# MLA query-rotation evacuation: the waits around bank 0, and an earlier schedule for the odd MLA heads

A Trainium2 kernel in raw Bass, reviewed for correctness before it was run.

## The reference

~~~python
import jax, jax.numpy as jnp
from jax import lax
import numpy as np
D_MODEL = 2048
BATCH = 1
SEQ = 512
DEPTH = 2
MIX_WIDTH = D_MODEL
EPS = 1e-6
BLOCK = 128
NEG = -1e30
SWA_WIDTH = MIX_WIDTH // 2
SWA_HEAD_DIM = 64
SWA_Q_HEADS = SWA_WIDTH // SWA_HEAD_DIM
SWA_KV_HEADS = 2
SWA_GROUP = SWA_Q_HEADS // SWA_KV_HEADS
WINDOW = 128
MLA_WIDTH = MIX_WIDTH - SWA_WIDTH
MLA_V_DIM = 128
MLA_HEADS = MLA_WIDTH // MLA_V_DIM
MLA_NOPE_DIM = 128
MLA_ROPE_DIM = 64
MLA_QK_DIM = MLA_NOPE_DIM + MLA_ROPE_DIM
Q_LORA_RANK = 384
KV_LORA_RANK = 256
ROPE_THETA = 10000.0
A_Q = SWA_Q_HEADS * SWA_HEAD_DIM
A_KV = SWA_KV_HEADS * SWA_HEAD_DIM
A_GATE = SWA_WIDTH
B_GATE = MLA_WIDTH
IN_WIDTH = A_Q + 2 * A_KV + A_GATE + Q_LORA_RANK + KV_LORA_RANK + MLA_ROPE_DIM + B_GATE
SPLIT_POINTS = (
    A_Q,
    A_Q + A_KV,
    A_Q + 2 * A_KV,
    A_Q + 2 * A_KV + A_GATE,
    A_Q + 2 * A_KV + A_GATE + Q_LORA_RANK,
    A_Q + 2 * A_KV + A_GATE + Q_LORA_RANK + KV_LORA_RANK,
    A_Q + 2 * A_KV + A_GATE + Q_LORA_RANK + KV_LORA_RANK + MLA_ROPE_DIM,
)
def rmsnorm(x, g):
    xf = x.astype(jnp.float32)
    y = xf * lax.rsqrt(jnp.mean(xf * xf, axis=-1, keepdims=True) + EPS) * g.astype(jnp.float32)
    return y.astype(x.dtype)
def rope(x, cos, sin):
    half = x.shape[-1] // 2
    x1, x2 = x[..., :half], x[..., half:]
    cos = cos.astype(x.dtype)
    sin = sin.astype(x.dtype)
    return jnp.concatenate([x1 * cos - x2 * sin, x2 * cos + x1 * sin], axis=-1)
def swa_attention(q, k, v, sinks):
    b, s = q.shape[0], q.shape[1]
    nb = s // BLOCK
    qb = q.reshape(b, nb, BLOCK, SWA_KV_HEADS, SWA_GROUP, SWA_HEAD_DIM)
    pad = ((0, 0), (BLOCK, 0), (0, 0), (0, 0))
    kp = jnp.pad(k, pad).reshape(b, nb + 1, BLOCK, SWA_KV_HEADS, SWA_HEAD_DIM)
    vp = jnp.pad(v, pad).reshape(b, nb + 1, BLOCK, SWA_KV_HEADS, SWA_HEAD_DIM)
    kk = jnp.concatenate([kp[:, :-1], kp[:, 1:]], axis=2)
    vv = jnp.concatenate([vp[:, :-1], vp[:, 1:]], axis=2)
    scores = jnp.einsum('bnqhgd,bnkhd->bnhgqk', qb, kk).astype(jnp.float32) * (SWA_HEAD_DIM ** -0.5)
    qi = jnp.arange(BLOCK)[:, None]
    ki = jnp.arange(2 * BLOCK)[None, :]
    delta = BLOCK + qi - ki
    key_pos = (jnp.arange(nb)[:, None] - 1) * BLOCK + jnp.arange(2 * BLOCK)[None, :]
    valid = ((delta >= 0) & (delta < WINDOW))[None] & (key_pos >= 0)[:, None, :]
    slopes = jnp.exp2(-8.0 * jnp.arange(1, SWA_Q_HEADS + 1, dtype=jnp.float32) / SWA_Q_HEADS)
    slopes = slopes.reshape(SWA_KV_HEADS, SWA_GROUP)
    alibi = -slopes[:, :, None, None] * delta.astype(jnp.float32)[None, None]
    scores = jnp.where(valid[None, :, None, None], scores + alibi, NEG)
    sink = sinks.astype(jnp.float32).reshape(SWA_KV_HEADS, SWA_GROUP, 1, 1)
    sink = jnp.broadcast_to(sink, scores.shape[:-1] + (1,))
    probs = jax.nn.softmax(jnp.concatenate([scores, sink], axis=-1), axis=-1)[..., :-1]
    out = jnp.einsum('bnhgqk,bnkhd->bnqhgd', probs.astype(v.dtype), vv)
    return out.reshape(b, s, SWA_WIDTH)
def mla_attention(c_q, c_kv, k_rope, q_a_g, kv_a_g, w_q_b, w_kv_b, cos, sin):
    b, s = c_q.shape[0], c_q.shape[1]
    q = (rmsnorm(c_q, q_a_g) @ w_q_b).reshape(b, s, MLA_HEADS, MLA_QK_DIM)
    q_nope = q[..., :MLA_NOPE_DIM]
    q_rope = rope(q[..., MLA_NOPE_DIM:], cos[:, None, :], sin[:, None, :])
    kv = (rmsnorm(c_kv, kv_a_g) @ w_kv_b).reshape(b, s, MLA_HEADS, MLA_NOPE_DIM + MLA_V_DIM)
    k_nope = kv[..., :MLA_NOPE_DIM]
    v = kv[..., MLA_NOPE_DIM:]
    k_r = rope(k_rope, cos, sin)
    nb = s // BLOCK
    qn_b = q_nope.reshape(b, nb, BLOCK, MLA_HEADS, MLA_NOPE_DIM).transpose(1, 0, 2, 3, 4)
    qr_b = q_rope.reshape(b, nb, BLOCK, MLA_HEADS, MLA_ROPE_DIM).transpose(1, 0, 2, 3, 4)
    key_pos = jnp.arange(s)
    scale = MLA_QK_DIM ** -0.5
    def one_block(args):
        qn, qr, i = args
        sc = (jnp.einsum('bqhd,bkhd->bhqk', qn, k_nope)
              + jnp.einsum('bqhd,bkd->bhqk', qr, k_r)).astype(jnp.float32) * scale
        q_pos = i * BLOCK + jnp.arange(BLOCK)
        mask = key_pos[None, :] <= q_pos[:, None]
        p = jax.nn.softmax(jnp.where(mask, sc, NEG), axis=-1)
        return jnp.einsum('bhqk,bkhd->bqhd', p.astype(v.dtype), v)
    out = lax.map(one_block, (qn_b, qr_b, jnp.arange(nb)))
    return out.transpose(1, 0, 2, 3, 4).reshape(b, s, MLA_WIDTH)
def first_inputs(seed: int = 0) -> dict:
    key = jax.random.key(seed)
    ks = jax.random.split(key, 11)
    f32 = jnp.float32
    x = jax.random.normal(ks[0], (BATCH, SEQ, D_MODEL), f32)
    attn_norm_g = 1.0 + 0.02 * jax.random.normal(ks[1], (DEPTH, D_MODEL), f32)
    w_in = jax.random.normal(ks[2], (DEPTH, D_MODEL, IN_WIDTH), f32) * D_MODEL ** -0.5
    swa_sinks = 0.5 * jax.random.normal(ks[3], (DEPTH, SWA_Q_HEADS), f32)
    q_a_norm_g = 1.0 + 0.02 * jax.random.normal(ks[4], (DEPTH, Q_LORA_RANK), f32)
    kv_a_norm_g = 1.0 + 0.02 * jax.random.normal(ks[5], (DEPTH, KV_LORA_RANK), f32)
    w_q_b = jax.random.normal(ks[6], (DEPTH, Q_LORA_RANK, MLA_HEADS * MLA_QK_DIM), f32) * Q_LORA_RANK ** -0.5
    w_kv_b = jax.random.normal(ks[7], (DEPTH, KV_LORA_RANK, MLA_HEADS * (MLA_NOPE_DIM + MLA_V_DIM)), f32) * KV_LORA_RANK ** -0.5
    w_out = jax.random.normal(ks[8], (DEPTH, MIX_WIDTH, D_MODEL), f32) * MIX_WIDTH ** -0.5
    final_norm_g = 1.0 + 0.02 * jax.random.normal(ks[9], (D_MODEL,), f32)
    return {"x": x, "attn_norm_g": attn_norm_g, "w_in": w_in, "swa_sinks": swa_sinks,
            "q_a_norm_g": q_a_norm_g, "kv_a_norm_g": kv_a_norm_g, "w_q_b": w_q_b,
            "w_kv_b": w_kv_b, "w_out": w_out, "final_norm_g": final_norm_g}
def first_block(x, attn_norm_g, w_in, swa_sinks, q_a_norm_g, kv_a_norm_g, w_q_b, w_kv_b, w_out, final_norm_g):
    b, s = x.shape[0], x.shape[1]
    pos = jnp.arange(s, dtype=jnp.float32)
    inv_freq = ROPE_THETA ** (-jnp.arange(0, MLA_ROPE_DIM, 2, dtype=jnp.float32) / MLA_ROPE_DIM)
    ang = pos[:, None] * inv_freq[None, :]
    cos, sin = jnp.cos(ang), jnp.sin(ang)
    for l in range(DEPTH):
        h = rmsnorm(x, attn_norm_g[l])
        proj = h @ w_in[l]
        qa, ka, va, ga, cq, ckv, kr, gb = jnp.split(proj, SPLIT_POINTS, axis=-1)
        ya = swa_attention(qa.reshape(b, s, SWA_Q_HEADS, SWA_HEAD_DIM),
                           ka.reshape(b, s, SWA_KV_HEADS, SWA_HEAD_DIM),
                           va.reshape(b, s, SWA_KV_HEADS, SWA_HEAD_DIM),
                           swa_sinks[l]) * jax.nn.silu(ga)
        yb = mla_attention(cq, ckv, kr, q_a_norm_g[l], kv_a_norm_g[l], w_q_b[l], w_kv_b[l],
                           cos, sin) * jax.nn.silu(gb)
        x = x + jnp.concatenate([ya, yb], axis=-1) @ w_out[l]
    return rmsnorm(x, final_norm_g)
DEPTH_2 = 1
N_META = 16
SB_HEADS = 8
SB_HEAD_DIM = D_MODEL // 16
SB_WIDTH = SB_HEADS * SB_HEAD_DIM
POOL_WINDOWS = (2, 4, 8, 16)
POOL_GROUPS = len(POOL_WINDOWS)
POOL_WIDTH = D_MODEL // 2
POOL_GROUP_DIM = POOL_WIDTH // POOL_GROUPS
Q_BLOCK = 128
RMS_EPS = 1e-6
IN_SIZES = (SB_WIDTH, SB_WIDTH, SB_WIDTH, SB_WIDTH, POOL_WIDTH, POOL_WIDTH, D_MODEL, D_MODEL)
IN_COLS = sum(IN_SIZES)
def rmsnorm_2(x, gain):
    xf = x.astype(jnp.float32)
    y = xf * lax.rsqrt(jnp.mean(xf * xf, axis=-1, keepdims=True) + RMS_EPS)
    return (y * gain.astype(jnp.float32)).astype(x.dtype)
def stick_breaking_block(q_blk, k_pre, v_pre, q0):
    nq = q_blk.shape[1]
    nk = k_pre.shape[1]
    z = jnp.einsum('bqhd,bkhd->bhqk', q_blk.astype(jnp.float32), k_pre.astype(jnp.float32)) * (SB_HEAD_DIM ** -0.5)
    qpos = q0 + jnp.arange(nq)
    kpos = jnp.arange(nk)
    causal = kpos[None, :] < qpos[:, None]
    log_1m_beta = jnp.where(causal, jax.nn.log_sigmoid(-z), 0.0)
    between = lax.cumsum(log_1m_beta, axis=3, reverse=True) - log_1m_beta
    a = jnp.where(causal, jnp.exp(jax.nn.log_sigmoid(z) + between), 0.0)
    o = jnp.einsum('bhqk,bkhd->bqhd', a, v_pre.astype(jnp.float32))
    return o
def stick_breaking_attention(q, k, v):
    L = q.shape[1]
    bounds = [(0, N_META)] + [(s, min(s + Q_BLOCK, L)) for s in range(N_META, L, Q_BLOCK)]
    outs = [stick_breaking_block(q[:, s:e], k[:, :e], v[:, :e], s) for (s, e) in bounds]
    return jnp.concatenate(outs, axis=1)
def multiscale_pool(u):
    L = u.shape[1]
    wmax = max(POOL_WINDOWS)
    c = jnp.cumsum(jnp.pad(u, ((0, 0), (wmax, 0), (0, 0))), axis=1)
    steps = jnp.arange(1, L + 1, dtype=jnp.float32)[None, :, None]
    outs = []
    for g, w in enumerate(POOL_WINDOWS):
        sl = slice(g * POOL_GROUP_DIM, (g + 1) * POOL_GROUP_DIM)
        win_sum = c[:, wmax:, sl] - c[:, wmax - w:wmax - w + L, sl]
        cnt = jnp.minimum(steps, float(w))
        outs.append(win_sum / cnt - u[:, :, sl])
    return jnp.stack(outs, axis=2)
def hybrid_layer(x, gain, w_in, pool_w, pool_scale, w_attn_up, w_pool_up, w_out):
    B, L, _ = x.shape
    h = rmsnorm_2(x, gain)
    zin = h @ w_in.astype(h.dtype)
    cuts = np.cumsum(IN_SIZES)[:-1].tolist()
    q, k, v, g_attn, u, g_pool, m_attn, m_pool = jnp.split(zin, cuts, axis=-1)
    q = q.reshape(B, L, SB_HEADS, SB_HEAD_DIM)
    k = k.reshape(B, L, SB_HEADS, SB_HEAD_DIM)
    v = v.reshape(B, L, SB_HEADS, SB_HEAD_DIM)
    o_attn = stick_breaking_attention(q, k, v).reshape(B, L, SB_WIDTH)
    o_attn = (o_attn * jax.nn.silu(g_attn.astype(jnp.float32))).astype(x.dtype)
    y_attn = o_attn @ w_attn_up.astype(x.dtype)
    pooled = multiscale_pool(u.astype(jnp.float32))
    mixed = jnp.einsum('blgc,gcd->blgd', pooled, pool_w.astype(jnp.float32)).reshape(B, L, POOL_WIDTH)
    o_pool = (mixed * pool_scale.astype(jnp.float32) * jax.nn.silu(g_pool.astype(jnp.float32))).astype(x.dtype)
    y_pool = o_pool @ w_pool_up.astype(x.dtype)
    merged = jax.nn.sigmoid(m_attn) * y_attn + jax.nn.sigmoid(m_pool) * y_pool
    return x + merged @ w_out.astype(x.dtype)
def second_inputs(seed: int = 0) -> dict:
    key = jax.random.key(seed)
    ks = jax.random.split(key, 10)
    f32 = jnp.float32
    x = jax.random.normal(ks[0], (BATCH, SEQ, D_MODEL), f32)
    meta_tokens = jax.random.normal(ks[1], (N_META, D_MODEL), f32)
    norm_gain = 1.0 + 0.02 * jax.random.normal(ks[2], (DEPTH_2, D_MODEL), f32)
    w_in = jax.random.normal(ks[3], (DEPTH_2, D_MODEL, IN_COLS), f32) * D_MODEL ** -0.5
    pool_w = jax.random.normal(ks[4], (DEPTH_2, POOL_GROUPS, POOL_GROUP_DIM, POOL_GROUP_DIM), f32) * POOL_GROUP_DIM ** -0.5
    pool_scale = 1.0 + 0.1 * jax.random.normal(ks[5], (DEPTH_2, POOL_WIDTH), f32)
    w_attn_up = jax.random.normal(ks[6], (DEPTH_2, SB_WIDTH, D_MODEL), f32) * SB_WIDTH ** -0.5
    w_pool_up = jax.random.normal(ks[7], (DEPTH_2, POOL_WIDTH, D_MODEL), f32) * POOL_WIDTH ** -0.5
    w_out = jax.random.normal(ks[8], (DEPTH_2, D_MODEL, D_MODEL), f32) * D_MODEL ** -0.5
    final_gain = 1.0 + 0.02 * jax.random.normal(ks[9], (D_MODEL,), f32)
    return {"x": x, "meta_tokens": meta_tokens, "norm_gain": norm_gain, "w_in": w_in,
            "pool_w": pool_w, "pool_scale": pool_scale, "w_attn_up": w_attn_up,
            "w_pool_up": w_pool_up, "w_out": w_out, "final_gain": final_gain}
def second_block(x, meta_tokens, norm_gain, w_in, pool_w, pool_scale, w_attn_up, w_pool_up, w_out, final_gain):
    B = x.shape[0]
    meta = jnp.broadcast_to(meta_tokens.astype(x.dtype)[None], (B, N_META, x.shape[2]))
    hs = jnp.concatenate([meta, x], axis=1)
    for layer in range(DEPTH_2):
        hs = hybrid_layer(hs, norm_gain[layer], w_in[layer], pool_w[layer], pool_scale[layer],
                          w_attn_up[layer], w_pool_up[layer], w_out[layer])
    return rmsnorm_2(hs, final_gain)[:, N_META:]
def setup_inputs(seed=0):
    out = dict(first_inputs(seed))
    for name, value in second_inputs(seed + 1).items():
        if name != "x":
            out[name + "_2"] = value
    return out
def reference(
    x, attn_norm_g, w_in, swa_sinks, q_a_norm_g, kv_a_norm_g, w_q_b, w_kv_b, w_out,
    final_norm_g, meta_tokens_2, norm_gain_2, w_in_2, pool_w_2, pool_scale_2, w_attn_up_2,
    w_pool_up_2, w_out_2, final_gain_2,
):
    x = first_block(
        x, attn_norm_g, w_in, swa_sinks, q_a_norm_g, kv_a_norm_g, w_q_b, w_kv_b, w_out,
        final_norm_g,
    )
    return second_block(
        x, meta_tokens_2, norm_gain_2, w_in_2, pool_w_2, pool_scale_2, w_attn_up_2, w_pool_up_2,
        w_out_2, final_gain_2,
    )
_drawn_inputs = setup_inputs
def setup_inputs(seed=0):
    import zlib
    import numpy as np
    out = dict(_drawn_inputs(seed))
    spreads = {}
    factors = {'attn_norm_g': 6.916,
     'swa_sinks': 3.745,
     'q_a_norm_g': 8.0,
     'kv_a_norm_g': 8.0,
     'meta_tokens_2': 4.388,
     'norm_gain_2': 5.622,
     'final_gain_2': 2.845}
    for name, (base, spread) in spreads.items():
        noise = np.random.default_rng([zlib.crc32(name.encode()), seed]).standard_normal(out[name].shape)
        drawn = base * np.exp(spread * noise) if base else spread * noise
        out[name] = __import__('jax').numpy.asarray(drawn.astype(out[name].dtype))
    for name, factor in factors.items():
        out[name] = (out[name] * factor).astype(out[name].dtype)
    return out
~~~

## The kernel before

This version passed the check below.

Parts that the change does not touch are left out, as marked.

~~~python
from contextlib import ExitStack
import concourse.bass as bass
from concourse import mybir
import numpy as np
P = 128
D = 2048
T = 512
KT = D // P
NB = T // P
META = 16
TM = T + META
SWA_GROUPS = 4
MLA_HEADS = 8
ROPE = 64
SB_HEADS = 8
POOL_WINDOWS = (2, 4, 8, 16)
EPS = 1e-6
RAW = 2
RING = 3
LO_BY_DVE = 8
ROPE_GAP = 2
MASKED = -1e30
SWA_SCALE = 64.0 ** -0.5
MLA_SCALE = 192.0 ** -0.5
SB_SCALE = 128.0 ** -0.5
C_KA, C_GA, C_CQ, C_CKV, C_KR, C_GB = 1024, 1280, 2304, 2688, 2944, 3008
C2_U, C2_GP, C2_MA, C2_MP = 4096, 5120, 6144, 8192
ALU = mybir.AluOpType
ACT = mybir.ActivationFunctionType
F32 = mybir.dt.float32
F32R = mybir.dt.float32r
AX_X = mybir.AxisListType.X
SCORE_AT = {"swa": (0, 128, 384, 640), "mla": (0, 128, 384, 768), "sb": (0, 144, 416, 816)}
PT_AT = {"swa": (0, 256, 512, 768), "mla": (0, 512, 896, 1152), "sb": (0, 512, 896, 1152)}
PT_COLS = {"swa": 896, "mla": 1280, "sb": 1280}
SB_COLS = 1344
MLA_ORDER = ((3,), (2,), (1, 0))
EARLY_READS = {"mla0": range(5), "mla1": range(2), "swa": (0,), "sb": (0, 1, 2)}
def plan_groups():
    groups = []
    def group(kind, l, i, ktiles, outs, **more):
        groups.append({**dict(kind=kind, l=l, i=i, chunks=[ktiles[a:a + 2] for a in range(0, len(ktiles), 2)],
                              outs=outs, banks=(0, 1, 2, 3)), **more})
    full = list(range(KT))
    for l in range(2):
        group("cq", l, 0, full, ["cq0", "cq1", "cq2", "kr"])
        group("ckv", l, 0, full, ["ckv0", "ckv1", "k", "v"])
        for i in range(SWA_GROUPS):
            group("swa", l, i, full, ["q0", "q1", "g0", "g1"])
        for i in range(2):
            group("gb", l, i, full, ["g0", "g1", "g2", "g3"])
        for h in range(0, MLA_HEADS, 2):
            group("mla0", l, h // 2, [], ["qr both", "qn", "kn", "v both, half the tokens", "v, other half"],
                  banks=(0, 1, 2, 3, 0))
            group("mla1", l, h // 2, [], ["qn", "kn"], banks=(2, 3))
        for i in range(4):
            group("wo", l, i, full, ["x0", "x1", "x2", "x3"])
    for h in range(SB_HEADS):
        group("sb", 2, h, full, ["q", "k", "v", "g"])
    for i in range(4):
        group("pool", 2, i, full, ["u0", "u1", "g0", "g1"])
    for i in range(8):
        group("mix", 2, i, full, ["a0", "a1", "p0", "p1"])
        group("up", 2, i, list(range(8)), ["a0", "a1", "p0", "p1"])
    for i in range(4):
        group("wo", 2, i, full, ["x0", "x1", "x2", "x3"])
    return groups
def plan_steps():
# ... lines 69 to 75 left out
    def later(gap, *step):
        rank = {"values": 1, "hi": 2, "output": 2, "read": 3, "mla_norm": 4, "gate_log": 5, "x_rest": 6}.get(step[0], 0)
        waiting.append((slot[0] + gap, rank, number[0], step))
        number[0] += 1
    def product(n, a, m, first, last):
        kind = groups[n]["kind"]
        steps.append(("mm", n, a, m, first, last))
        if last and m in EARLY_READS.get(kind, ()):
            if kind in ("mla0", "mla1"):
                if m < 3:
                    steps.append(("hi", n, m))
                else:
                    later(5 - m, "hi", n, m)
                if kind == "mla0" and m == 0:
                    later(ROPE_GAP, "rotate", n)
            lag = {3: 3, 4: 2}.get(m) if kind == "mla0" else None
            if lag is None:
                steps.append(("read", n, m))
# ... lines 94 to 96 left out
        for item in sorted(w for w in waiting if w[0] <= slot[0]):
            steps.append(item[3])
            waiting.remove(item)
    def head(kind, l, h, e, gaps):
        j = len(heads)
        heads.append(dict(kind=kind, l=l, h=h, e=e, j=j))
# ... lines 103 to 123 left out
    for n, g in enumerate(groups):
        kind, l, i = g["kind"], g["l"], g["i"]
        if kind == "cq" or (kind == "sb" and i == 0):
            later(27 if n == 0 else 12, "sum_x", l)
            later(30 if n == 0 else 16, "spread_x", l, 0)
            if l == 2:
                later(18, "spread_x", l, 1)
        if kind in ("mla0", "mla1"):
            queries, others = {"mla0": ((0, 1), (2, 3, 4)), "mla1": ((0,), (1,))}[kind]
            a = chunk(n, "q_b", [0, 1])
            for m in queries:
# ... lines 135 to 141 left out
        else:
            last = len(g["chunks"]) - 1
            for c, kts in enumerate(g["chunks"]):
                a = chunk(n, kind, kts)
                for m in range(4):
                    product(n, a, m, c == 0, c == last)
                if kind in ("sb", "pool"):
                    steps.append(("meta", n, a, c))
                if kind == "gb" and i == 1 and c == 3:
# ... lines 151 to 153 left out
                if kind == "wo" and c == 5:
                    steps.append(("x_fetch", n))
                if c == 4 and ((kind == "pool" and i > 0) or (kind == "mix" and i == 0)):
                    t = i - 1 if kind == "pool" else 3
                    a = chunk(n, "pool_w", [t])
                    steps.append(("pool_mix", a, t))
        if kind not in ("mla0", "mla1"):
            steps.append(("evac", n))
        if kind == "wo":
            for mm in range(4):
                if n < len(groups) - 1:
                    later(2 * mm + 1, "x_rest", n, mm)
                else:
                    steps.append(("x_rest", n, mm))
        if kind == "cq":
            later(9, "norm_latent", l, 0)
            later(17, "spread_latent", l, 0)
        if kind == "ckv":
            later(8, "norm_latent", l, 1)
            later(14, "spread_latent", l, 1)
            later(22, "swa_values", l)
        if kind == "swa":
            later(2, "q_split", n)
            for k in range(4):
                at = (1, 9, 16, 23)[k]
                turn = at + (6 if k == 0 else 5)
                head("swa", l, 2 * i + k // 2, k % 2, [(at, "swa_scores"), (at + 2, "swa_norm"), (turn, "transpose"),
                                                       (turn + 2, "values")])
        if kind == "mla0":
            head("mla", l, 2 * i, 0, [(1, "mla_scores"), (1, "mla_norm"), (4, "transpose"), (7, "values"),
                                      (10, "output")])
        if kind == "mla1":
            head("mla", l, 2 * i + 1, 0, [(4, "mla_scores"), (4, "mla_norm"), (7, "transpose"),
                                          (8 if i < 3 else 10, "values"), (12, "output")])
        if kind in ("sb", "pool"):
            later(3, "meta_fold", n)
        if kind == "sb":
            later(4, "meta_kv", n)
            head("sb", 2, i, 0, [(3, "sb_values"), (6, "sb_scores"), (8, "sb_scores2"), (12, "sb_scan"),
                                 (15, "sb_exp"), (20, "transpose"), (22, "transpose2"), (25, "values")])
        if kind == "pool":
            later(4, "pool", n)
        if kind in ("swa", "gb", "sb", "pool", "mix"):
            at = (5, 8, 11) if kind == "swa" else (2, 4, 6)
            for k in range(4 if kind == "gb" and i == 1 else 1):
                if kind == "gb" and i == 1:
                    at = ((4, 7, 9), (11, 13, 15), (22, 28, 30), (32, 38, 40))[k]
                for gap, name in zip(at, ("gate_log", "gate_min", "gate_mul")):
                    later(gap, name, n, k)
    assert not waiting
    steps.append(("finish",))
    ordered, due = [], []
    for at, step in enumerate(steps):
        ordered.append(step)
        c = step[2] if step[0] in ("mm", "meta") else step[1] if step[0] == "pool_mix" else None
        if c is not None:
            behind = [s for s in steps[at + 1:at + 60] if s[0] in ("mm", "meta") and s[2] == c]
            if not behind and c + RING < len(chunks):
                due.append(("load", c + RING))
        if due and steps[at + 1][0] not in ("hi", "read"):
            ordered.append(due.pop())
    return ordered, chunks, heads
def hybrid_program(nc, a, out):
# ... lines 217 to 244 left out
    for h in heads:
        h["score0"], h["turn0"], h["y0"] = banks_scored, banks_turned, ys
        banks_scored += {"swa": 2, "mla": 3, "sb": 3}[h["kind"]]
        banks_turned += {"swa": 2, "mla": 3, "sb": 4}[h["kind"]]
        ys += 0 if h["kind"] == "swa" and h["e"] == 0 else 1
    first_sb = next(h["j"] for h in heads if h["kind"] == "sb")
    y_count = {(h["kind"], h["l"], h["h"]): h["y0"] + 1 for h in heads}
    x_scr = [nc.dram_tensor(f"x_scr{l}", (D, T), F32, kind="Internal").ap() for l in range(2)]
    latent_scr = nc.dram_tensor("latent_scr", (2, P, 13 * T), F32, kind="Internal").ap()
    merged_scr = nc.dram_tensor("merged_scr", (KT, P, 2 * T), F32, kind="Internal").ap()
    with ExitStack() as ctx:
        def sb(name, shape, dt=F32):
            return ctx.enter_context(nc.sbuf_tensor(name, shape, dt))
        def sem(name):
            return ctx.enter_context(nc.semaphore(name))
# ... lines 260 to 294 left out
        bank = [ctx.enter_context(nc.psum_tensor(f"bank{i}", [P, T], F32)) for i in range(4)]
        work = [ctx.enter_context(nc.psum_tensor(f"work{i}", [P, T], F32)) for i in range(3)]
        o_bank = ctx.enter_context(nc.psum_tensor("o_bank", [P, T], F32))
        G_ATTN = (0, 16)
        G_NORM2, G_FINAL1, G_FINAL2, G_BOTH = 32, 48, 64, 80
        G_LATENT = ((96, 99), (101, 104))
        G_POOL = 106
# ... lines 302 to 317 left out
            if m < 3:
                return (None, qn_mla(0), kn_mla(0))[m]
            return v_mla(g["i"])[:, :, 2 * (m - 3):2 * (m - 3) + 2, :].rearrange("p s b c -> p s (b c)")
        y_flat = mixed[:, 8:16, :, :].rearrange("p k s t -> p (k s t)")
        kr_new = y_flat[:, 5 * 2 * T:5 * 2 * T + 3 * T].rearrange("p (n t) -> p n t", n=3)
        k_swa = y_flat[:, 2048:4096].rearrange("p (e s t) -> p e s t", e=2, s=2)
        v_swa = y_flat[:, 0:1536].rearrange("p (s b c) -> p s b c", s=2, b=NB)
        k_sb = y_flat[:, 0:2 * TM].rearrange("p (s t) -> p s t", s=2)
        q_sb = y_flat[:, 1056:2080].rearrange("p (s t) -> p s t", s=2)
        v_sb = y_flat[:, 2080:3104].rearrange("p (s b c) -> p s b c", s=2, b=NB)
        vm_sb, ptm_sb = y_flat[:, 3104:3232], y_flat[:, 3232:3744]
        merged = pt[:, :, :].rearrange("p s t -> p (s t)")[:, 0:2048].rearrange("p (k s t) -> p k s t", k=2, s=2)
        pooled = merged
        def x_slot(m):
            return (probs, probs2)[m % 4 // 2][:, T * (m % 2):T * (m % 2) + T]
        meta_root = gate[:, 1, 0:META]
        causal, strict = gate[:, 0, 0:P], gate[:, 0, P:2 * P]
        meta = gate[:, 0, 2 * P:2 * P + KT * META].rearrange("p (k t) -> p k t", k=KT)
        def gate_views(gi, part):
            kind = groups[gi]["kind"]
            if kind == "sb":
                return [(gate[:, 0:1, :], tmp[:, 0:1, :])]
            if kind == "gb" and groups[gi]["i"] == 1:
                return [(buf[:, part:part + 1, :], (acc, acc2, sq, r_x)[part][:, :].unsqueeze(1))]
            if kind in ("mix", "gb"):
                return [(buf[:, 2 * k:2 * k + 2, :], mix_gate(k)) for k in range(2)]
            return [(gate[:, :, :], tmp[:, :, :])]
        def rotated_before(gi):
            return 4 * groups[gi]["l"] + groups[gi]["i"]
        def mix_gate(k):
            return (probs, probs2)[k][:, 0:2 * T].rearrange("p (k t) -> p k t", k=2)
        raw_landed = [sem(f"raw_landed{i}") for i in range(RAW)]
        hi_ready = sem("hi_ready")
        lo_ready = sem("lo_ready")
        mm_done = sem("mm_done")
        bank_free = sem("bank_free")
        tile_ready = sem("tile_ready")
        meta_read = sem("meta_read")
        folded = sem("folded")
        fold_read = sem("fold_read")
        scores_read = sem("scores_read")
        scored = sem("scored")
        probs_ready = sem("probs_ready")
        turned = sem("turned")
        pt_hi = sem("pt_hi")
        pt_lo = sem("pt_lo")
        pv_done = sem("pv_done")
        sin_done = sem("sin_done")
        queries_rotated = sem("queries_rotated")
        y_done = sem("y_done")
        y_hi = sem("y_hi")
        v_turned = sem("v_turned")
        v_ready = sem("v_ready")
        sum_in = sem("sum_in")
        sum_out = sem("sum_out")
# ... lines 373 to 389 left out
        gate_out = sem("gate_out")
        mla_hi = sem("mla_hi")
        meta_kv_ready = sem("meta_kv_ready")
        const_ready = sem("const_ready")
# ... lines 394 to 410 left out
        def turn_banks(kind, name):
            return {"swa": (0, 1), "mla": (0, 1, 2), "sb": (0, 1) if name == "transpose" else (2,)}[kind]
        LATENTS = 13 * T
        const_loads = [(a["ident"], ident[:, :]), (a["ones"], ones[:, :]),
# ... lines 415 to 419 left out
        N_CONST = len(const_loads)
# ... lines 421 to 425 left out
        def pieces(c):
# ... lines 427 to 458 left out
            if what == "sb":
                w = a["w_in_2"][0]
                return [((128 * m, 128 * m + 128), rows(w, 1024 * m + 128 * i, 128)) for m in range(4)]
            if what == "pool":
                w = a["w_in_2"][0]
                return [((0, 256), rows(w, C2_U + 256 * i, 256)), ((256, 512), rows(w, C2_GP + 256 * i, 256))]
# ... lines 465 to 488 left out
        def _(sp):
# ... lines 490 to 506 left out
            for step in steps:
# ... lines 508 to 515 left out
                elif step[0] == "x_fetch":
                    g = groups[step[1]]
                    l, i = g["l"], g["i"]
                    if i == 0 and l < 2:
                        sp.wait_ge(y_done, y_count["mla", l, MLA_HEADS - 1])
                    elif i == 0:
                        sp.wait_ge(tile_ready, tile("up", 2, 7, 3) + 1)
# ... lines 523 to 542 left out
        def _(act):
# ... lines 544 to 617 left out
            for step in steps:
# ... lines 619 to 655 left out
                elif name == "hi":
# ... lines 657 to 659 left out
                    act.wait_ge(mm_done, tile_done[gi, m])
                    if g["kind"] == "mla0" and m == 0:
                        for p0 in range(0, P, 32):
                            q0 = p0 ^ 32
                            ins = act.activation(probs2[p0:p0 + 32, T:2 * T], src[q0:q0 + 32, :], ACT.Copy)
                    else:
                        ins = act.activation(mla_dst(g, m)[:, 0], src[:, :], ACT.Copy)
                    ins.then_inc(mla_hi, 1)
                elif name in ("gate_log", "gate_min"):
                    gates(step[1], step[2], name == "gate_min")
                elif name == "swa_scores":
# ... lines 671 to 679 left out
                    act.activation(stat[:, 3, :], stat[:, 1, :], ACT.Exp,
                                   bias=sinks[:, h["l"], head_no:head_no + 1]).then_inc(from_act, 1)
                elif name == "mla_scores":
                    for blocks in MLA_ORDER:
                        asked()
                        for i in blocks:
                            at, w = SCORE_AT["mla"][i], P * (i + 1)
                            ins = act.activation(probs[:, at:at + w], score_bank("mla", i), ACT.Exp,
                                                 bias=stat[:, 1, i:i + 1], scale=MLA_SCALE,
                                                 accum_out=stat[:, 2, i:i + 1])
# ... lines 690 to 708 left out
                        act.wait_ge(turned, h["turn0"] + 4)
                        act.activation(ptm_sb[32:32 + META, :], o_bank[0:META, :], ACT.Copy)
                        act.activation(ptm_sb[0:META, :], o_bank[0:META, :], ACT.Copy).then_inc(pt_hi, 1)
        @block.gpsimd
        def _(pool):
            def weight_lo(c):
                pool.wait_ge(hi_ready, c + 1)
                nk, w = n_k(c), width(c)
                raw = w_raw[:, c % RAW, 0:nk, 0:w]
                hi = w_hi[:, c % RING, 0:nk, 0:w].bitcast(F32)
                lo = w_lo[:, c % RING, 0:nk, 0:w]
                if chunks[c][1] == "swa":
                    raw = raw.rearrange("p k (x a j c) -> p (k x) a j c", x=2, a=2, j=2)
                    hi = hi.rearrange("p k (x j a c) -> p (k x) a j c", x=2, a=2, j=2)
                    lo = lo.rearrange("p k (x j a c) -> p (k x) a j c", x=2, a=2, j=2)
                    nc.gpsimd.tensor_tensor(lo[:, :, 0], raw[:, :, 0], hi[:, :, 0], ALU.subtract)
                    raw, hi, lo = raw[:, :, 1], hi[:, :, 1], lo[:, :, 1]
                nc.gpsimd.tensor_tensor(lo, raw, hi, ALU.subtract).then_inc(lo_ready, 1)
            pool.wait_ge(lo_ready, LO_BY_DVE)
            outputs = 0
            for step in steps:
                name = step[0]
                if name == "load" and step[1] >= LO_BY_DVE:
                    weight_lo(step[1])
                elif name == "hi" and groups[step[1]]["kind"] == "mla0" and step[2] == 0:
                    g = groups[step[1]]
                    swapped = probs2[:, T:2 * T]
                    pool.wait_ge(mla_hi, 28 * g["l"] + 7 * g["i"] + 1)
                    nc.gpsimd.tensor_tensor(swapped, swapped, sin[:, :], ALU.mult).then_inc(sin_done, 1)
                elif name == "output":
                    h = heads[step[1]]
                    y = mixed[:, 8 + h["h"]]
                    outputs += 1
                    pool.wait_ge(y_hi, outputs)
                    nc.gpsimd.tensor_tensor(y[:, 1], tmp[:, 0, :], y[:, 0].bitcast(F32), ALU.subtract
                                            ).then_inc(y_done, 1)
        @block.tensor
        def _(pe):
            sums, metas, folds = [0], [0], [0]
            def three(dst, lhs, rhs, start, stop, skip=False):
                pe.matmul(dst, lhs[0], rhs[0], start=start, stop=False, skip_group_check=skip)
                pe.matmul(dst, lhs[0], rhs[1], start=False, stop=False, skip_group_check=skip)
                return pe.matmul(dst, lhs[1], rhs[0], start=False, stop=stop, skip_group_check=skip)
            def partition_sum(src, n):
                pe.wait_ge(sum_in, sums[0] + 1)
                if sums[0] > 0:
                    pe.wait_ge(sum_read, sums[0])
                pe.matmul(work[1][:, 0:n], ones[:, :], src, start=True, stop=True).then_inc(sum_out, 1)
                sums[0] += 1
            def token_sums(dst, src, first=True, last=True):
                for b in range(NB):
                    ins = pe.matmul(dst[:, 2 * b:2 * b + 2], src[:, b * P:(b + 1) * P], ones[:, 0:2],
                                    start=first and b == 0, stop=last, skip_group_check=True)
                return ins
            def sums_wanted():
# ... lines 764 to 766 left out
            def wait_operands(gi, m, kt):
# ... lines 768 to 773 left out
                if (kind == "cq" and l > 0) or (kind == "sb" and i == 0):
                    pe.wait_ge(tile_ready, tile("wo", l - 1, kt // 4, kt % 4) + 1)
                if kind == "mla0" and kt == 0 and i == 0:
                    pe.wait_ge(lat_fetched, 16 * (l + 1))
                if kind == "wo" and l < 2 and i == 0:
                    pe.wait_ge(y_done, y_count["swa", l, kt] if kt < 8 else y_count["mla", l, kt - 8])
                if kind == "up" and i == 0 and kt == 0:
                    pe.wait_ge(y_done, ys)
                    pe.wait_ge(pool_done, 4)
                if kind == "wo" and l == 2 and i == 0:
                    if kt < 14:
                        pe.wait_ge(merged_back[kt // 2], 16)
                    else:
                        pe.wait_ge(tile_ready, tile("up", 2, 7, 3) + 1)
            def very_first_product():
                pe.wait_ge(hi_ready, 1)
                for kt in range(2):
                    pe.wait_ge(x_hi, kt + 1)
                    pe.matmul(bank[0][:, :], w_hi[:, 0, kt, 0:P], act_in[:, kt, 0, :], start=kt == 0, stop=False)
                pe.wait_ge(lo_ready, 1)
                for kt in range(2):
                    pe.matmul(bank[0][:, :], w_lo[:, 0, kt, 0:P], act_in[:, kt, 0, :], start=False, stop=False)
                for kt in range(2):
                    pe.wait_ge(x_read, kt + 1)
                    ins = pe.matmul(bank[0][:, :], w_hi[:, 0, kt, 0:P], act_in[:, kt, 1, :], start=False, stop=False)
                ins.then_inc(mm_done, 1)
            def product(gi, c, m, first, last):
                g = groups[gi]
                kind, l, i = g["kind"], g["l"], g["i"]
                what, kts = chunks[c][1:]
                if c == 0 and m == 0:
                    very_first_product()
                    return
                if first and bank_before[gi, m] is not None:
                    pe.wait_ge(bank_free, bank_before[gi, m] + 1)
                pe.wait_ge(lo_ready, c + 1)
                hi, lo = w_hi[:, c % RING], w_lo[:, c % RING]
                for kk, kt in enumerate(kts):
                    wait_operands(gi, m, kt)
                    start, stop = first and kk == 0, last and kk == len(kts) - 1
                    if kind == "mla0" and m >= 3:
                        x = latent(3 + kt)
                        for b in range(2):
                            tokens = slice((2 * (m - 3) + b) * P, (2 * (m - 3) + b + 1) * P)
                            ins = three(bank[g["banks"][m]][:, 256 * b:256 * b + 256], (x[:, 0, tokens], x[:, 1, tokens]),
                                        (hi[:, kk, 128:384], lo[:, kk, 128:384]),
                                        start and b == 0, stop and b == 1, skip=True)
                        continue
                    if kind in ("mla0", "mla1"):
                        cols = (128, 256) if kind == "mla0" and m == 0 else (0, 128)
                        x = latent(kt if what == "q_b" else 3 + kt)
                    else:
                        cols = (128 * m, 128 * m + 128)
                        if kind == "up":
                            x = mixed[:, kt + 8 * (m // 2)]
                        elif kind == "wo" and l < 2:
                            x = mixed[:, kt]
                        else:
                            x = act_in[:, kt]
                    ins = three(bank[g["banks"][m]][:, :],
                                (hi[:, kk, cols[0]:cols[1]], lo[:, kk, cols[0]:cols[1]]),
                                (x[:, 0, :], x[:, 1, :]), start, stop)
                ins.then_inc(mm_done, 1)
            def meta_product(gi, c, first, last):
                if first and metas[0] > 0:
                    pe.wait_ge(meta_read, metas[0])
                elif first:
                    pe.wait_ge(pt_lo, heads[first_sb]["turn0"])
                c0 = 128 if groups[gi]["kind"] == "sb" else 0
                cols = slice(c0, c0 + 256)
                for kk, kt in enumerate(chunks[c][2]):
                    x = meta_in[:, kt, :, :].rearrange("p s t -> p (s t)")
                    pe.matmul(work[0][0:2 * META, 0:256], x, w_hi[:, c % RING, kk, cols],
                              start=first and kk == 0, stop=False, skip_group_check=True)
                    ins = pe.matmul(work[0][0:META, 0:256], x[:, 0:META], w_lo[:, c % RING, kk, cols],
                                    start=False, stop=last and kk == 1, skip_group_check=True)
                ins.then_inc(mm_done, 1)
                metas[0] += last
            def after_mla(h):
                return h["kind"] == "mla" and heads[h["j"] - 1]["kind"] == "mla"
            def y_before(g):
                return heads[first_sb + g["i"]]["y0"] if g["kind"] == "sb" else ys
# ... lines 856 to 859 left out
            for step in steps:
# ... lines 861 to 908 left out
                elif name == "swa_scores":
# ... lines 910 to 914 left out
                    for i in range(NB):
# ... lines 916 to 921 left out
                        if i % 2:
                            ins.then_inc(scored, 1)
                elif name in ("mla_scores", "sb_scores", "sb_scores2"):
                    h = heads[step[1]]
                    sbk = name != "mla_scores"
                    scores_free(h)
                    if sbk:
# ... lines 929 to 931 left out
                    else:
                        pe.wait_ge(tile_ready, tile("mla0", h["l"], h["h"] // 2, 2) + 1)
                        pe.wait_ge(queries_rotated, rotated_before(group_at["mla0", h["l"], h["h"] // 2]) + 1)
                    if sbk:
                        pe.wait_ge(v_ready, 2 + h["h"] + 1)
                        pe.wait_ge(meta_kv_ready, h["h"] + 1)
                    if name == "sb_scores2":
                        pe.wait_ge(scores_read, h["h"] + 1)
                    for i in {"mla_scores": range(NB)[::-1], "sb_scores": range(3), "sb_scores2": (3,)}[name]:
                        w = (i + 1) * P
                        dst = score_bank(h["kind"], i)
# ... lines 943 to 973 left out
                elif name in ("transpose", "transpose2"):
# ... lines 975 to 993 left out
                    if name == "transpose2":
# ... lines 995 to 998 left out
                        ins.then_inc(turned, 1)
                elif name == "values":
                    h = heads[step[1]]
                    kind, l = h["kind"], h["l"]
                    pe.wait_ge(pt_lo, h["turn0"] + {"swa": 2, "mla": 3, "sb": 4}[kind])
                    if h["y0"] and h["e"] == 0:
                        pe.wait_ge(y_done, h["y0"])
                    if kind == "swa":
                        pe.wait_ge(v_ready, l + 1)
                    if kind == "mla":
                        pe.wait_ge(tile_ready, tile("mla0", l, h["h"] // 2, 4) + 1)
                    if kind == "sb":
                        pe.wait_ge(v_ready, 2 + h["h"] + 1)
                        pe.matmul(o_bank[:, :], vm_sb, ptm_sb, start=True, stop=False, skip_group_check=True)
                    for j in range(NB):
                        at = PT_AT[kind][j]
                        w = (min(2, NB - j) if kind == "swa" else NB - j) * P
                        if kind == "swa":
                            v = v_swa[:, :, j, 64 * h["e"]:64 * h["e"] + 128]
                        elif kind == "mla":
                            v = v_mla(h["h"] // 2)[:, :, j, P * (h["h"] % 2):P * (h["h"] % 2) + P]
                        else:
# ... lines 1021 to 1050 left out
        def _(v):
            seq, got, sums, metas, vts, gates, his = [0], [0], [0], [0], [0], [0], [0]
            def link(ins):
                ins.then_inc(v_seq, 1)
# ... lines 1055 to 1089 left out
            def head_rows(e):
                return slice(64 * e, 64 * e + 64)
            def full(gi, m):
                v.wait_ge(mm_done, tile_done[gi, m])
            def rotate(swapped, c):
                link(v.tensor_tensor(swapped, swapped, sin[:, :], ALU.mult))
                link(v.tensor_tensor(c, c, swapped, ALU.add))
            def gate_answer():
                gates[0] += 1
                v.wait_ge(gate_out, gates[0])
            def add_square(first, dst, k_sq):
                v.wait_ge(x_squared, k_sq + 1)
                if first:
                    v.tensor_copy(dst, sq[:, :]).then_inc(x_sq, 1)
                else:
# ... lines 1105 to 1111 left out
            def evac_x(gi, g):
# ... lines 1113 to 1122 left out
                for mm in range(4):
                    m, kx = 4 * i + mm, KT * l + 4 * i + mm
                    if l < 2 and kx >= 4:
                        v.wait_ge(x_saved[m % 4], 16 * (kx // 4))
                    full(gi, mm)
                    new = buf[:, mm, :] if l < 2 else x_plain[:, m, :]
                    v.tensor_tensor(new, bank[mm][:, :], x_slot(m), ALU.add).then_inc(x_new, 1)
# ... lines 1130 to 1147 left out
            def evac(gi):
# ... lines 1149 to 1153 left out
                def scaled(m, dst):
                    full(gi, m)
                    v.tensor_tensor(dst, bank[m][:, :], r_x[:, :], ALU.mult).then_inc(bank_free, 1)
                def bank_read(m):
# ... lines 1158 to 1209 left out
                elif kind == "sb":
# ... lines 1211 to 1215 left out
                    return
                elif kind == "pool":
                    for m in range(2):
                        scaled(m, (probs, probs2)[m][:, META:TM])
                    for m in range(2):
                        scaled(2 + m, gate[:, m, :])
                    bank_read(3)
                    signal(gate_in)
                    read_meta(gi)
                elif kind == "mix":
                    for m in range(4):
                        scaled(m, buf[:, m, :])
                    bank_read(3)
                    signal(gate_in)
                elif kind == "up":
                    if i > 0:
                        v.wait_ge(merged_saved, 16 * i)
                    for m in range(4):
                        full(gi, m)
                        s = mix_gate(m // 2)[:, m % 2, :]
                        v.tensor_tensor(s, bank[m][:, :], s, ALU.mult).then_inc(bank_free, 1)
                    bank_read(3)
                    for m in range(2):
                        cols = slice(T * m, T * m + T)
                        link(v.tensor_tensor(probs[:, cols], probs[:, cols], probs2[:, cols], ALU.add))
                        link(split(act_in[:, 14 + m] if i == 7 else merged[:, m], probs[:, cols]))
                for m in range(4):
                    signal(tile_ready)
            def read_mla(gi, m):
                g = groups[gi]
                src, dst = bank[g["banks"][m]], mla_dst(g, m)
                his[0] += 1
                v.wait_ge(mla_hi, his[0])
                if g["kind"] == "mla0" and m == 0:
                    v.tensor_tensor(probs2[:, 0:T], src[:, :], cos[:, :], ALU.mult).then_inc(bank_free, 1)
                    v.wait_ge(bank_free, tile_no[gi, m] + 1)
                else:
                    v.tensor_tensor(dst[:, 1], src[:, :], dst[:, 0].bitcast(F32), ALU.subtract).then_inc(bank_free, 1)
                    v.wait_ge(bank_free, tile_no[gi, m] + 1)
                signal(tile_ready)
            def rotate_queries(gi):
                c, swapped = probs2[:, 0:T], probs2[:, T:2 * T]
                v.wait_ge(sin_done, rotated_before(gi) + 1)
                link(v.tensor_tensor(c, c, swapped, ALU.add))
                for e in range(2):
                    ins = v.tensor_copy(qr_mla(e)[ROPE * e:ROPE * e + ROPE, :], c[ROPE * e:ROPE * e + ROPE, :])
                link(ins)
                for e in range(2):
                    own, other = slice(ROPE * e, ROPE * e + ROPE), slice(ROPE * (1 - e), ROPE * (1 - e) + ROPE)
                    ins = v.tensor_tensor(qr_mla(e)[other, :], c[own, :], qr_mla(e)[own, :].bitcast(F32),
                                          ALU.subtract)
                ins.then_inc(queries_rotated, 1)
            def read(gi, m):
                g = groups[gi]
                kind, i = g["kind"], g["i"]
                if kind in ("mla0", "mla1"):
                    read_mla(gi, m)
                    return
                if kind == "sb" and i == 0 and m == 0:
                    for s in range(4):
                        v.wait_ge(x_saved[s], 16 * (KT // 4) * 2)
                full(gi, m)
                dst = gate[:, 1, :] if m == 2 else tmp[:, m, :]
                v.tensor_tensor(dst, bank[m][:, :], r_x[:, :], ALU.mult).then_inc(bank_free, 1)
                v.wait_ge(bank_free, tile_no[gi, m] + 1)
# ... lines 1281 to 1324 left out
            for step in steps:
# ... lines 1326 to 1367 left out
                elif name == "gate_mul":
                    gate_answer()
                    g = groups[step[1]]
                    for n, (x, b) in enumerate(gate_views(*step[1:])):
                        if g["kind"] == "pool":
                            for m in range(2):
                                col = G_POOL + 2 * g["i"] + m
# ... lines 1375 to 1485 left out
                elif name == "swa_norm":
# ... lines 1487 to 1493 left out
                    signal(probs_ready)
                elif name == "mla_scores":
                    h = heads[step[1]]
                    for n, blocks in enumerate(MLA_ORDER):
                        v.wait_ge(scored, h["score0"] + n + 1)
                        for i in blocks:
                            ins = v.tensor_reduce(stat[:, 0, i:i + 1], score_bank("mla", i), AX_X, ALU.max)
                        link(ins)
                        cols = slice(blocks[-1], blocks[0] + 1)
                        ask(v.tensor_scalar(stat[:, 1, cols], stat[:, 0, cols], -MLA_SCALE, None, ALU.mult))
                elif name == "mla_norm":
                    for blocks in MLA_ORDER:
                        answer()
# ... lines 1507 to 1580 left out
def kernel(**inputs):
# ... lines 1582 to 1614 left out
    a = {n: nc.dram_tensor(f"in_{n}", v.shape, _mybir.dt.from_np(v.dtype), kind="ExternalInput").ap()
         for n, v in arrays.items()}
    out = nc.dram_tensor("outT", (D, T), _mybir.dt.float32, kind="ExternalOutput").ap()
# ... lines 1618 to 1621 left out
~~~

## The change

The change shortens the MLA part of the first block. The scores, normalisation and transposes of every odd head move one product earlier, as do the values of the last pair's odd head. VectorE now takes the cosine product of the rotary query tile as soon as the matmul is complete, instead of after ScalarE's half-swapped copy of that tile. Because VectorE's `bank_free` then no longer implies that ScalarE has finished, TensorE gets its own wait on `mla_hi` before it reuses bank 0 for tile 4.

~~~diff
--- before.py
+++ after.py
@@ -182,10 +182,10 @@
         if kind == "mla0":
             head("mla", l, 2 * i, 0, [(1, "mla_scores"), (1, "mla_norm"), (4, "transpose"), (7, "values"),
                                       (10, "output")])
         if kind == "mla1":
-            head("mla", l, 2 * i + 1, 0, [(4, "mla_scores"), (4, "mla_norm"), (7, "transpose"),
-                                          (8 if i < 3 else 10, "values"), (12, "output")])
+            head("mla", l, 2 * i + 1, 0, [(3, "mla_scores"), (3, "mla_norm"), (6, "transpose"),
+                                          (8 if i < 3 else 9, "values"), (12, "output")])
         if kind in ("sb", "pool"):
             later(3, "meta_fold", n)
         if kind == "sb":
             later(4, "meta_kv", n)
@@ -341,8 +341,10 @@
                 return [(buf[:, part:part + 1, :], (acc, acc2, sq, r_x)[part][:, :].unsqueeze(1))]
             if kind in ("mix", "gb"):
                 return [(buf[:, 2 * k:2 * k + 2, :], mix_gate(k)) for k in range(2)]
             return [(gate[:, :, :], tmp[:, :, :])]
+        def swaps_before(gi):
+            return 28 * groups[gi]["l"] + 7 * groups[gi]["i"]
         def rotated_before(gi):
             return 4 * groups[gi]["l"] + groups[gi]["i"]
         def mix_gate(k):
             return (probs, probs2)[k][:, 0:2 * T].rearrange("p (k t) -> p k t", k=2)
@@ -732,9 +734,9 @@
                     weight_lo(step[1])
                 elif name == "hi" and groups[step[1]]["kind"] == "mla0" and step[2] == 0:
                     g = groups[step[1]]
                     swapped = probs2[:, T:2 * T]
-                    pool.wait_ge(mla_hi, 28 * g["l"] + 7 * g["i"] + 1)
+                    pool.wait_ge(mla_hi, swaps_before(step[1]) + 1)
                     nc.gpsimd.tensor_tensor(swapped, swapped, sin[:, :], ALU.mult).then_inc(sin_done, 1)
                 elif name == "output":
                     h = heads[step[1]]
                     y = mixed[:, 8 + h["h"]]
@@ -805,8 +807,10 @@
                     very_first_product()
                     return
                 if first and bank_before[gi, m] is not None:
                     pe.wait_ge(bank_free, bank_before[gi, m] + 1)
+                if first and kind == "mla0" and m == 4:
+                    pe.wait_ge(mla_hi, swaps_before(gi) + 1)
                 pe.wait_ge(lo_ready, c + 1)
                 hi, lo = w_hi[:, c % RING], w_lo[:, c % RING]
                 for kk, kt in enumerate(kts):
                     wait_operands(gi, m, kt)
@@ -1244,13 +1248,14 @@
             def read_mla(gi, m):
                 g = groups[gi]
                 src, dst = bank[g["banks"][m]], mla_dst(g, m)
                 his[0] += 1
-                v.wait_ge(mla_hi, his[0])
                 if g["kind"] == "mla0" and m == 0:
+                    full(gi, m)
                     v.tensor_tensor(probs2[:, 0:T], src[:, :], cos[:, :], ALU.mult).then_inc(bank_free, 1)
                     v.wait_ge(bank_free, tile_no[gi, m] + 1)
                 else:
+                    v.wait_ge(mla_hi, his[0])
                     v.tensor_tensor(dst[:, 1], src[:, :], dst[:, 0].bitcast(F32), ALU.subtract).then_inc(bank_free, 1)
                     v.wait_ge(bank_free, tile_no[gi, m] + 1)
                 signal(tile_ready)
             def rotate_queries(gi):
~~~

## The check

The check is the build for the chip, then a run in the instruction-level simulator with its race detector on. The run must end, and the outputs must be finite and agree with the reference within bounds. The ways it can end:

A. it passes
B. a data race: two accesses to the same memory (SBUF, PSUM or DRAM) that nothing orders, a PSUM bank conflict among them
C. a semaphore race: a wait that different increments can meet, or an increment or clear that is not ordered with a wait and can change what the wait sees
D. deadlock or hang: instructions wait on each other for ever, whether the build finds the cycle, the simulator stops, or the run times out
E. NaN or inf turns up in an output or on the way
F. wrong values: finite, but they differ from the reference by more than the check allows
G. a read of memory that was never written or still holds another tile's data, or an access out of bounds
H. the build refuses the kernel: no space, an operand or instruction that the hardware rules do not allow, or a check of the builder such as low-precision accumulation
I. the chip stops the program with an error

## The review, before the run

**Bank 0 in `mla0`, tile 0 (most risk).** Two engines read this PSUM tile.

- ScalarE, in step `hi`, waits for `mm_done` and issues four activations. Each reads `src[q0:q0 + 32, :]`, and together they read all 128 partitions and 512 columns. Only the last one increments `mla_hi`.
- VectorE, in `read_mla`, reads `src[:, :]` for the product with `cos`.

Before, `v.wait_ge(mla_hi, his[0])` put the VectorE read after all four copies. Now tile 0 waits only on `full(gi, m)`, which is `mm_done >= tile_done[gi, m]`, the same event that releases ScalarE. Nothing orders the two reads any more.

VectorE's earlier work does not separate them. The `hi` and `read` steps are adjacent in the list, and neither engine waits for the other between them. By the cycle table, a 512-column ScalarE PSUM read costs about 172 + 512 cycles, near 0.57 us, so the four take over 2 us. VectorE's read is about 0.66 us. If both start on `mm_done`, they overlap in the same bank and quadrants.

The destinations are disjoint, `probs2[:, 0:T]` against `probs2[:, T:2 * T]`, so this is not a value dependency. It is a bank conflict. The Trainium skill's page "PSUM — Partial Sum Buffer" says a ScalarE read and a VectorE read of one bank and quadrant collide, and that colliding reads mostly return wrong data. The other MLA tiles stay safe because their subtraction waits for `mla_hi`. The score reads of `MLA_ORDER` also appear to pass a bank to ScalarE only through `ask`/`asked`.

**Reuse of bank 0 by tile 4.** `banks=(0, 1, 2, 3, 0)`, so tile 4 overwrites bank 0. `bank_free` now proves only VectorE's read. The new `pe.wait_ge(mla_hi, swaps_before(gi) + 1)` covers ScalarE's. An `mla0`/`mla1` pair makes 5 + 2 = 7 increments and a layer 4 × 7 = 28, so tile 0's copy is number 28l + 7i + 1. The count is right. Later users of bank 0 follow tile 4. Safe.

**Counter `his`.** It still advances for tile 0, so tile 1 waits for 28l + 7i + 2. One engine increments `mla_hi`, in order. No semaphore race.

**`probs2`.** GpSimd multiplies the swapped half after `mla_hi`. `rotate_queries` waits for `sin_done` before adding the halves. Earlier gate use of `probs2` ends with VectorE's own `gate_mul`, after `gate_answer()`. The lost wait protected none of this. Safe.

**Schedule.** With three q_b k-tiles in two chunks, `mla0` has 7 product steps and `mla1` has 3. The odd head's scores now come before the next tile 1 completes. They still follow the even head's transposes, and the visible waits on `queries_rotated` and through `scores_free` remain. The odd transposes still follow the even values, so `pt` is not overwritten early. The odd values still follow the even output, which the `y_done` wait also enforces. For the last pair, gap 9 lies after the transposes at 6 and before the output at 12. Safe as far as the visible code shows.

**Deadlock.** All engines walk one step list. The new TensorE wait is met by a `hi` step that precedes product 4 in that list and needs only product 0. No cycle.

**Shapes, numerics, uninitialised reads.** No operand, dtype or formula changes, and `probs2[:, 0:T]` is written before the rotation reads it. Safe.

**Least trust:** the tile 0 branch of `read_mla`. The author restored the order of write after read with the TensorE wait, but not the order between the two readers. The remaining doubt is whether the detector counts two reads of one bank as a conflict.

A 25%, B 66%, C 2%, D 2%, E 0.5%, F 2%, G 1%, H 1%, I 0.5%.

Forecast: B.

## The result

The version failed with a data race.

~~~text
PsumBankConflict: PSUM bank conflict (core 0): Activation READ(bank0) and the earlier DVE READ(bank0) both use PSUM bank 0, partitions 32-63, and nothing orders them: the earlier instruction is DVE instruction #402 and engine Activation is only synchronized with DVE instructions through #399. Two engines may not access one 2048-byte PSUM bank within the same 32-partition quadrant at the same time, reads included and whether or not their bytes overlap (here partitions 0-127 on DVE and 32-63 on Activation): the bank is one single-ported RAM per partition and the hardware does not arbitrate. On trn2 the NEFF runs to completion and NRT reports TRAINIUM_NC_ERROR_TYPE_PSUM_COLLISION (NRT_EXEC_COMPLETED_WITH_ERR, code 1004), a colliding read can return corrupted data and a colliding Activation or DVE write is mostly dropped; measured for every pairing of a PE write, an Activation read or write and a DVE read or write in one block, clean across quadrants and across banks. Order the two with a semaphore wait, or put them on different banks. (neuron-cc's scheduler fences such pairs, in a pass concourse does not run; Tile serializes the accesses to each PSUM bank.)
Prior Instruction I-22587 : DVE TensorTensor wait:S[mm_done]>=259 out=[dt.float32@probs2_set:[[1344, 128], [1, 512]]] in=[dt.float32@bank0_set:[[512, 128], [1, 512]], dt.float32@cos_set:[[512, 128], [1, 512]]] op=AluOpType.mult  update:S[bank_free]++1
Current Instruction I-2363 : ACT Activation wait:S[mm_done]>=259 out=[dt.float32@probs2_set+512:[[1344, 32], [1, 512]]] in=[dt.float32@bank0_set+16384:[[512, 32], [1, 512]], 0, 1, 0] func=ActivationFunctionType.Copy 
~~~

## The repair

A later version passed the same check. Against the failing version:

~~~diff
--- before.py
+++ after.py
@@ -655,18 +655,19 @@
                     g = groups[step[1]]
                     new_x_hi(g["l"], 4 * g["i"] + step[2], xk[0])
                     xk[0] += 1
                 elif name == "hi":
                     gi, m = step[1:]
                     g = groups[gi]
                     src = bank[g["banks"][m]]
                     act.wait_ge(mm_done, tile_done[gi, m])
                     if g["kind"] == "mla0" and m == 0:
+                        act.wait_ge(bank_free, tile_no[gi, m] + 1)
                         for p0 in range(0, P, 32):
                             q0 = p0 ^ 32
                             ins = act.activation(probs2[p0:p0 + 32, T:2 * T], src[q0:q0 + 32, :], ACT.Copy)
                     else:
                         ins = act.activation(mla_dst(g, m)[:, 0], src[:, :], ACT.Copy)
                     ins.then_inc(mla_hi, 1)
                 elif name in ("gate_log", "gate_min"):
                     gates(step[1], step[2], name == "gate_min")
                 elif name == "swa_scores":
~~~

## Why

**The fault.** Bank 0 holds tile 0 of an `mla0` group, and two engines read it. In step `hi`, ScalarE waits on `act.wait_ge(mm_done, tile_done[gi, m])` and issues four copies of `src[q0:q0 + 32, :]`. In step `read`, VectorE multiplies `src[:, :]` by `cos`.

In the version that passed, `v.wait_ge(mla_hi, his[0])` stood before both branches of `read_mla`. `mla_hi` is incremented by the last of ScalarE's four copies, so VectorE's read came after all of them. The change moved that wait into the `else` branch and gave tile 0 `full(gi, m)`, which waits on `mm_done`. Both engines were then released by the same matmul, and neither waited for the other.

**The tool's message.** Both instructions carry `wait:S[mm_done]>=259`.

- The VectorE instruction reads all of `bank0`, writes `probs2` from column 0 and updates `bank_free`. It is the `cos` product.
- The ScalarE instruction reads from `bank0_set+16384`, which is 32 × 512, so partition 32. It writes at `probs2_set+512`, which is partition 0, column 512. That is the first of the four copies, `p0 = 0` and `q0 = 32`.

The value 259 fits the first `mla0` group of layer 0. The earlier groups are `cq`, `ckv`, four `swa` and two `gb`, eight groups of 8 chunks × 4 products, or 256 increments. The last product of tile 0 is then the third in its group: tiles 0 and 1 of the first `q_b` chunk, then tile 0 of the second. This assumes that the lines left out of the plan add no further products.

The two destinations are disjoint, so no value depends on the order of the reads. The conflict is over the bank itself: partitions 32-63 are one quadrant that both instructions use.

**The repair.** One line does it: `act.wait_ge(bank_free, tile_no[gi, m] + 1)`, before the four copies. VectorE's `cos` product increments `bank_free`, and `read_mla` itself waits for `tile_no[gi, m] + 1` right after that increment. All four copies therefore start after VectorE's read has completed. This is a cure, not a way to quiet the checker: it is a real wait on an increment attached to the reading instruction.

It also adds no cycle, because tile 0's VectorE read no longer waits for `mla_hi`. The order is now matmul, VectorE, ScalarE, the reverse of the original. TensorE's wait on `mla_hi` before tile 4 is still needed, since `bank_free` alone says nothing about ScalarE's later copies.

**What has nothing to do with it.** The repair shows only this hunk and passed. The earlier gaps for the odd heads, the helper `swaps_before`, the new TensorE wait and the later place of `v.wait_ge(mla_hi, his[0])` for the other tiles are therefore all sound under this check.

**Not settled.** Whether the repaired order keeps the time that the change aimed to gain is not shown. Restoring the old wait for tile 0 should also remove the conflict; not run on top of the new schedule.

## On a chip

Yes, it would do harm when the two reads overlap, which is likely because one event releases both: by the skill's PSUM page, a ScalarE read and a VectorE read of one bank and quadrant collide, the run ends with status 1004, and colliding readers mostly get wrong data, here the rotary queries. This rests on that page and on the tool's message; no chip run of this kernel is shown.

## The review in hindsight

The review was right in letter, place and mechanism. The deciding step was to ask what else the removed wait had ordered. The new TensorE wait restored the order of ScalarE's reads before the next write, and it would have been easy to stop there. The review examined the other pair, the two readers, as well: "Now tile 0 waits only on `full(gi, m)`, which is `mm_done >= tile_done[gi, m]`, the same event that releases ScalarE. Nothing orders the two reads any more."

It then separated disjoint destinations from a shared bank. It also checked that the adjacent `hi` and `read` steps hold no other wait between the engines. The tool's message shows the same `mm_done` value on both instructions.

Its remaining doubt about this place, "whether the detector counts two reads of one bank as a conflict", is answered by the tool: "reads included and whether or not their bytes overlap". The places it called safe, among them the count for tile 4, the counter `his` and the earlier schedule, are borne out by the repaired version, which keeps them all and passes.

## What to carry to other kernels

When a change weakens or moves a wait, list every pair of accesses that the old wait ordered, not only the write that needed protecting; here the order between write and reads was restored and the order between the two readers was lost. On PSUM, two readers on different engines need an order as well if they touch the same bank and 32-partition quadrant, even when their outputs are disjoint. Two engines whose only wait is on the same matmul event are unordered with each other.
